# A transformer block with sparse attention, output projection and gated MLP

A Trainium2 kernel in Tile, and a series of changes to it. Each change is traced through the code, then its result is given.

The kernel loads and scales the input, splits operands into high and low float32r halves, and forms products on the tensor engine in PSUM banks of 512 fp32 columns. Attention runs as sixteen units of one kind, head group and query tile. Each unit's scores, softmax, scaling, transposes and value products are spread over the tensor, vector, scalar and Pool engines, with projection and output-projection work filling the gaps. `Plan.order` simulates these operations with modelled times, ranks and slot counts, and `emit` issues them in the resulting order, which `keep_in_program_order` holds. Tiles come from tagged slots of fixed number, and Tile adds the waits between engines from the accesses in emitted order.

## The inputs

The reference program's inputs, by name, type and shape:

~~~text
x: float32 [1, 512, 1024]
p: float32 [1, 1, 512, 256]
attn_pre_g: float32 [1, 1024]
w_in: float32 [1, 1024, 2072]
cmp_pe_k: float32 [1, 32, 64]
cmp_w1_k: float32 [1, 2048, 128]
cmp_w2_k: float32 [1, 128, 64]
cmp_pe_v: float32 [1, 32, 64]
cmp_w1_v: float32 [1, 2048, 128]
cmp_w2_v: float32 [1, 128, 64]
sinks: float32 [1, 8]
w_o: float32 [1, 1024, 1024]
attn_post_g: float32 [1, 1024]
mlp_pre_g: float32 [1, 1024]
w_gate_up: float32 [1, 1024, 5632]
conv_w: float32 [1, 3, 2816]
conv_b: float32 [1, 2816]
w_down: float32 [1, 2816, 1024]
mlp_post_g: float32 [1, 1024]
w_ple: float32 [1, 256, 1024]
w_ple_gate: float32 [1, 1024, 1024]
~~~

## The kernel

This version passes the check below. Parts that the changes do not touch are left out, as marked.

~~~python
from bisect import insort
from contextlib import contextmanager
import numpy as np
import concourse.bass as bass
import concourse.tile as tile
from concourse import mybir
F32 = mybir.dt.float32
F32R = mybir.dt.float32r
I32 = mybir.dt.int32
AF = mybir.ActivationFunctionType
ALU = mybir.AluOpType
P = 128
T = 512
D = 1024
KC = D // P
NFF = 22
NQT = T // P
HD = 64
NCMP = 32
EPS = 1e-6
BIG = 1e34
SLOPES = [float(np.float32(2.0 ** (-(h + 1) / 2.0))) for h in range(16)]
C_GPRE, C_GPOST, C_GMLP, C_GMPOST = 0, 8, 16, 24
C_CW = 32
C_CB = C_CW + 3 * NFF
C_SINK = C_CB + NFF
C_PEK = C_SINK + 8
C_PEV = C_PEK + 16
NCOL = C_PEV + 16
URGENT = -100000
FILL = 100000
LATE = 200000
SLOTS = {"u": 26, "kn": 4, "p": 6, "pt": 3, "tt": 2, "wh": 6}
YTAG = ["kn"] * 3 + ["tt"] + ["p"] * 2 + ["pt"] * 2 + ["u"] * 14
NPLAIN = 8
SEVEN = range(9, NFF)
DIRECT = 3
NB = 4
H = T // 2
HALF = [slice(h * H, (h + 1) * H) for h in range(2)]
TCARGS = dict(schedule_with_timeline_sim=True)
WARM = 9
EARLY = 5
PAIRS = 2
UNITS = 3
SHIFT = {("px", 2): 0.71, ("v", 4): 1.34, ("pm", 2): 3.07, ("t", 3): -0.58, ("lo", 2): 1.83, ("s", 3): 0.78,
         ("e", 3): -0.05, ("m", 4): 0.56, ("wl", 2): -0.54, ("ol", 3): -0.5, ("fe", 3): 1.38, ("oh", 2): -0.52,
         ("h", 3): 0.03, ("l", 3): 0.57}
ORDER = [(k, g, qt) for k in "ns" for g in range(2) for qt in (3, 0, 2, 1)]
PLE_PS = ["mm", "s", "mm", "s", "mm", "s", "o", "s"]
ETAG = ["pt", "u", "u", "u"]
LATE_PS = ["mm", "s", "mm", "s", "s", "mm", "s", "s"]
CYC = ["s", "o", "t", "t", "s", "mm", "s", "mm"]
class Plan:
    LAG = 0.17
    LAGPE = 0.33
    def __init__(self, rooms):
        self.rooms = rooms
        self.ops = {}
        self.users = {}
        self.busy = {p: [] for p in rooms}
    def held(self, room, token):
        self.users[token] = set()
        self.busy[room].append(token)
    def add(self, name, eng, us, rank, f, after=(), take=(), use=(), land=0.0, beside=None):
        assert name not in self.ops, name
        if rank < 100:
            rank += SHIFT.get((name[0], len(name)), 0.0)
        self.ops[name] = (eng, us, rank, f, [a for a in after if a], list(take), land, beside)
        for _, token in take:
            self.users.setdefault(token, set()).add(name)
        for token in use:
            self.users.setdefault(token, set()).add(name)
    def order(self, free):
        ops, done, out, rel = self.ops, {}, [], {}
        todo, uses, then, since, left = {}, {}, {}, {}, {}
        open_ = {t: set(u) for t, u in self.users.items()}
# ... lines 78 to 91 left out
        def ready(name):
            t, take = since[name], ops[name][5]
            for room in {r for r, _ in take}:
                k = sum(r == room for r, _ in take)
                ends = sorted(rel.get(x, never) for x in self.busy[room])
                over = len(ends) + k - self.rooms[room]
                if over > 0:
                    t = max(t, ends[over - 1])
            return t
        while len(out) < len(ops):
            best = None
            for eng, names in todo.items():
                pick, f = None, free.get(eng, 0.0)
                for name in names:
                    r = ready(name)
                    if r >= never:
                        continue
                    t = max(r, f, free.get(ops[name][7], 0.0))
                    if pick is None or t < pick[0] - 1e-9:
                        pick = (t, name)
                    if t <= f + 1e-9:
                        break
                if pick and (best is None or pick[0] < best[0] - 1e-9):
                    best = (*pick, eng)
            assert best, {e: n[:3] for e, n in todo.items()}
            t, name, eng = best
            op = ops[name]
            todo[eng].remove(name)
            free[eng] = t + op[1]
            if op[7]:
                free[op[7]] = t + op[1]
            done[name] = t + op[1] + op[6]
            out.append((t, name))
            for room, token in op[5]:
                self.busy[room] = [x for x in self.busy[room] if rel.get(x, never) > t] + [token]
            for token in uses.get(name, ()):
                open_[token].discard(name)
                if not open_[token]:
                    rel[token] = max(done[u] + (self.LAGPE if ops[u][0] == "PE" else self.LAG) for u in self.users[token])
            for n in then.get(name, ()):
                e = ops[n][0]
                since[n] = max(since[n], done[name] + (0.0 if e == eng else self.LAGPE if eng == "PE" else self.LAG))
                left[n] -= 1
                if not left[n]:
                    insort(todo.setdefault(e, []), n, key=rank)
        self.done = done
        return out
    def emit(self, **free):
        for _, name in self.order(free):
            self.ops[name][3]()
class Block:
    def __init__(self, tc, io, ctx):
# ... lines 144 to 147 left out
        self.cp = en(tc.tile_pool(name="const", bufs=1))
        self.up = en(tc.tile_pool(name="u", bufs=1))
        self.wrp = en(tc.tile_pool(name="wr", bufs=2))
        self.rp = en(tc.tile_pool(name="rb", bufs=2))
        self.sp = en(tc.tile_pool(name="s", bufs=4))
        self.tp = en(tc.tile_pool(name="tiny", bufs=2))
        self.dp = en(tc.tile_pool(name="away", bufs=1, space=bass.MemoryType.DRAM))
        self.pp = en(tc.tile_pool(name="ps", bufs=1, space=bass.MemoryType.PSUM))
# ... lines 156 to 161 left out
    def prio(self, base):
# ... lines 163 to 167 left out
        tc.cur_priority = keep
    def nm(self, s):
        self.n += 1
        return f"{self.phase}_{s}_{self.n}"
    def u(self, shape, dtype=F32, tag="u"):
        return self.up.tile(shape, dtype, tag=tag, name=self.nm("u"), bufs=SLOTS[tag])
    def s(self, shape, dtype=F32, tag="s"):
        return self.sp.tile(shape, dtype, tag=tag, name=self.nm("s"), bufs={"s": 4, "as": 2}[tag])
    def tiny(self, shape, tag, dtype=F32, bufs=2):
        return self.tp.tile(shape, dtype, tag=tag, name=self.nm(tag), bufs=bufs)
    def ps(self, tag):
        bufs = {"mm": 2, "s": 3, "t": 2, "o": 1}[tag]
        return self.pp.tile([P, T], F32, tag=tag, name=self.nm("ps" + tag), bufs=bufs)
    ROT = ["mm", "s", "t", "mm", "s", "t", "s", "o"]
    def weight(self, src, n=1024, hi_by="act", lo="dve", tag="wh", early=False, keep=False):
# ... lines 183 to 185 left out
        hi, lw = (self.up.tile([P, n], F32R, tag=t, name=self.nm("wh"), bufs=SLOTS[t]) for t in tags)
# ... lines 187 to 196 left out
    def raw(self, src, n=1024, tag="wr"):
        t = (self.wrp.tile([P, n], F32, tag="wr", name=self.nm("wr")) if tag == "wr" else self.u([P, n], F32, tag))
        self.nc.sync.dma_start(t, src)
        return t
# ... lines 201 to 209 left out
    def gemm_steps(self, ps, wt, xs, start=True, stop=True):
        n = len(xs)
        for i, x in enumerate(xs):
            self.mm3(ps, wt, i * P, x, start and i == 0, stop and i == n - 1)
            yield
    def gemm(self, *a, **k):
        for _ in self.gemm_steps(*a, **k):
            pass
    def rstd(self, acc, cname, copy=True):
        with self.prio(URGENT):
            y = self.rstd_col(acc, cname)
            return y, self.rstd_row(y, cname, copy)
    def rstd_col(self, acc, cname, tag="t"):
# ... lines 223 to 231 left out
        y = self.cp.tile([P, n], F32, name=cname + "c")
        nc.gpsimd.tensor_tensor(y, v, self.mhalf[:, 0:n], op=ALU.pow)
        return y
    def rstd_row(self, y, cname, copy=True, tag="t"):
# ... lines 236 to 243 left out
        rb = self.rp.tile([P, T], F32, tag="rb", name=cname + "b")
        nc.vector.tensor_copy(rb, pb)
        return rb
    def square_acc(self, acc, src, first, last=False, eng=None):
        nc = self.nc
        if first:
            nc.scalar.activation(acc, src, AF.Square)
        else:
            sq = self.s([P, src.shape[1]])
            nc.scalar.activation(sq, src, AF.Square)
            (eng or (nc.vector if last else nc.gpsimd)).tensor_add(acc, acc, sq)
    def load_late(self, dst, src):
        self.tc.keep_in_program_order(self.nc.sync.dma_start(dst, src))
    def move(self, dst, src):
        self.nc.sync.dma_start(dst.bitcast(F32), src.bitcast(F32))
    def consts(self):
        nc, cp = self.nc, self.cp
        self.cols = cp.tile([P, NCOL], F32, name="cols")
        nc.scalar.dma_start(self.cols, self.io["cols"])
        self.ones = cp.tile([P, 1], F32, name="ones")
        nc.gpsimd.memset(self.ones, 1.0)
        self.mhalf = cp.tile([P, NQT], F32, name="mhalf")
# ... lines 266 to 271 left out
        self.ident = cp.tile([P, P], F32, name="ident")
        nc.gpsimd.memset(self.ident, 1.0)
        nc.gpsimd.affine_select(out=self.ident, in_=self.ident, compare_op=ALU.is_equal, fill=0.0, base=0,
                                pattern=[[-1, P]], channel_multiplier=1)
    def col(self, i):
        return self.cols[:, i : i + 1]
    def bias_tables(self):
# ... lines 279 to 297 left out
        self.rowok = self.cp.tile([P, 1], F32, name="rowok")
        nc.gpsimd.affine_select(out=self.rowok, in_=self.ones, compare_op=ALU.is_ge, fill=0.0, base=-31,
                                pattern=[[0, 1]], channel_multiplier=1)
        self.nsink = self.cp.tile([P, 8], F32, name="nsink")
        nc.vector.tensor_scalar(self.nsink, self.cols[:, C_SINK : C_SINK + 8], -1.0, None, op0=ALU.mult)
        self.qscale = self.cp.tile([P, 8], F32, name="qscale")
# ... lines 304 to 306 left out
    def load_x(self):
# ... lines 308 to 314 left out
        for c in range(KC):
# ... lines 316 to 320 left out
            keep(nc.sync.dma_start(wr, self.io["wv"][c]))
            raws.append((xt, wr))
        def squares(c):
            if c == 0:
                keep(nc.scalar.activation(acc, raws[0][0], AF.Square))
            else:
                sq = self.s([P, T])
                keep(nc.scalar.activation(sq, raws[c][0], AF.Square))
                keep(nc.vector.tensor_add(acc, acc, sq))
        for c, (xt, wr) in enumerate(raws):
            g = self.u([P, 2, T], F32R)
            hi, lo = (self.u([P, 408], F32R, "wh") for _ in range(2))
            keep(nc.scalar.activation(g[:, 0, :], xt, AF.Copy, scale=self.col(C_GPRE + c)))
            if c == 0:
                keep(nc.vector.tensor_copy(hi, wr))
            else:
                keep(nc.scalar.activation(hi, wr, AF.Copy))
            keep(nc.vector.tensor_sub(lo, wr, hi.bitcast(F32)))
            keep(nc.vector.scalar_tensor_tensor(g[:, 1, :], xt, self.col(C_GPRE + c), g[:, 0, :].bitcast(F32),
                                                op0=ALU.mult, op1=ALU.subtract))
            self.wv.append((hi, lo))
            self.xg.append(g)
            if c > 0:
                squares(c - 1)
        squares(KC - 1)
        self.xacc = acc
    def v_natural(self):
        self.phase = "vnatural"
        nc = self.nc
        NV = 408
# ... lines 351 to 362 left out
        self.gate = self.cp.tile([P, NQT, 24], F32, name="gate")
# ... lines 364 to 375 left out
    def proj_weight(self, f, lo="dve"):
        return self.weight(self.io["win"][f], lo=lo)
# ... lines 378 to 390 left out
    def proj_q(self, wt, f):
# ... lines 392 to 397 left out
        self.q[f] = q
    def proj_k(self, wt, dst):
        t = yield from self.proj(wt)
        for g in range(2):
# ... lines 402 to 405 left out
    def compress_in(self, w, c_pe):
# ... lines 407 to 412 left out
        NX = 66
# ... lines 414 to 429 left out
    def compress(self, hi, lo, w1):
        self.phase = "compress"
        nc = self.nc
        NX = 66
# ... lines 434 to 446 left out
    def compress_hidden(self, rs):
        self.phase = "compress"
        nc = self.nc
        NX = 66
# ... lines 451 to 462 left out
    def first_q(self, f):
        self.phase = "projq"
        self.ordered = True
        for _ in self.proj_q(self.proj_weight(f), f):
            pass
        self.ordered = False
    def compress_out(self, hk, hv):
# ... lines 470 to 489 left out
        self.vc = self.cp.tile([P, 2, 2, HD], F32R, name="vc")
# ... lines 491 to 498 left out
        self.pair = [pair[:, i] for i in range(PAIRS)]
    def scale_rows(self, ap, col, gate=1.0):
        self.tc.keep_in_program_order(self.nc.gpsimd.tensor_scalar(ap, ap, col, gate, op0=ALU.mult, op1=ALU.mult))
    def score(self, o, lhs, kh, kl):
        keep = self.tc.keep_in_program_order
        keep(self.nc.tensor.matmul(o, lhs, kh, start=True, stop=False))
        keep(self.nc.tensor.matmul(o, lhs, kl, start=False, stop=True))
    def soft(self, dst, src, bias, slope, first, out):
        self.tc.keep_in_program_order(self.nc.vector.tensor_tensor_reduce(
            dst, src, bias, op0=ALU.add, op1=ALU.min, scale=slope, scalar=first, accum_out=out))
    def exp(self, p, nm, sm):
        self.tc.keep_in_program_order(self.nc.scalar.activation(p, p, AF.Exp, bias=nm, scale=-1.0, accum_out=sm))
    def plan_units(self, plan, qready):
# ... lines 512 to 519 left out
        for i, (kind, g, qt) in enumerate(units):
# ... lines 521 to 523 left out
            S, V = i - 1.0, float(i)
            def tile_p(r, u=u, kind=kind, qt=qt):
                n = (qt + 1) * P
                per = max(1, 1024 // (2 * n)) if kind == "n" else 4
# ... lines 528 to 541 left out
            def begin(f, phase=phase):
                def run():
                    self.phase = phase
                    f()
                return run
            op = lambda name, eng, us, rank, f, *rest, begin=begin, **kw: a(name, eng, us, rank, begin(f), *rest, **kw)
            if kind == "n":
                kh, kl = self.kn[g]
                n = (qt + 1) * P
                per = max(1, 1024 // (2 * n))
                slopes = SLOPES[8 + 4 * g : 12 + 4 * g]
                bias, cb = self.dist[:, T - n :], self.dist_c[:, qt, :]
                segs = {0: [(0, 160, 2)], 3: [(0, 256, 1), (NCMP, T, 1), (NCMP + T, T, 1)]}.get(
                    qt, [(0, NCMP + n, 1), (NCMP + T, n, 1)])
                for r in range(4):
                    x = S + r / 4
                    f = 2 * g + r // 2
                    def scores(r, b, seg, u=u, kh=kh, kl=kl, f=f, qt=qt, first=tile_p, small=small):
                        if b == 0:
                            if r == 0:
                                small()
                            first(r)
                        ps = u["ps", r, b] = self.ps("s")
                        k0, w, m = seg
                        if m == 1:
                            ks = [t.rearrange("p a n -> p (a n)")[:, k0 : k0 + w] for t in (kh, kl)]
                            o = ps[:, :w]
                        else:
                            ks = [t[:, :, k0 : k0 + w] for t in (kh, kl)]
                            o = ps[:, : 2 * w].rearrange("p (a n) -> p a n", a=2)
                        self.score(o, self.q[f][:, r % 2, qt * P : (qt + 1) * P], *ks)
                    for b, seg in enumerate(segs):
                        take = [("ps", ("ps", i, r, b))]
                        if b == 0:
                            take += [("p", ("p", i, r // per))] if r % per == 0 else []
                            take += [("un", ("un", i))] if r == 0 else []
                        op(("s", i, r, b), "PE", 2 * stream(seg[1] * seg[2]), x + 0.01 * b,
                           lambda r=r, b=b, seg=seg, scores=scores: scores(r, b, seg),
                           [qready.get(f), ("s", i, r, b - 1) if b else ("s", i, r - 1, 0) if r else None], take, [("q", f)])
                    where = {0: [(0, 0, NCMP), (0, NCMP, n), (0, 160, n)], 3: [(0, 0, NCMP), (1, 0, n), (2, 0, n)]}.get(
                        qt, [(0, 0, NCMP), (0, NCMP, n), (1, 0, n)])
                    for b, (sb, c0, w) in enumerate(where):
                        def soft(r=r, b=b, sb=sb, c0=c0, w=w, u=u, per=per, n=n, slope=slopes[r], bias=(cb if b == 0 else bias)):
                            dst = u["pc"][:, r, :] if b == 0 else u["pk", r // per][:, r % per, b - 1, :n]
                            self.soft(dst, u["ps", r, sb][:, c0 : c0 + w], bias, slope, 3e38, u["nm"][:, r, b : b + 1])
                        op(("m", i, r, b), "DVE", soft_us(w), x + 0.01 * (b == 2), soft, [("s", i, r, sb)], (), [("ps", i, r, sb)])
                        if b:
                            def ex(r=r, b=b, u=u, per=per, n=n):
                                self.exp(u["pk", r // per][:, r % per, b - 1, :n], u["nm"][:, r, b : b + 1], u["sm"][:, r, b : b + 1])
                            op(("e", i, r, b), "ACT", exp_us(n), x + 0.01 * (b == 2), ex, [("m", i, r, b)])
                    if r < 3:
                        op(("rc", i, r), "DVE", 0.08, x, lambda r=r, u=u: keep(
                            nc.vector.reciprocal(u["rc"][:, r, 1:3], u["sm"][:, r, 1:3])), [("e", i, r, 1), ("e", i, r, 2)])
                    else:
                        def px(u=u):
                            keep(nc.gpsimd.tensor_sub(u["pc"], u["pc"], u["nm"][:, :, 0:1].broadcast_to([P, 4, NCMP])))
                        op(("px", i), "POOL", 0.37, x, px, [("m", i, rr, 0) for rr in range(4)])
                        op(("pe", i), "ACT", 0.2, x + 0.05, lambda u=u: keep(
                            nc.scalar.activation(u["pc"], u["pc"], AF.Exp, scale=-1.0)), [("px", i)])
# ... lines 601 to 604 left out
                    for b in range(2):
                        def scale(r=r, b=b, u=u, per=per, n=n, h=4 * g + r, qt=qt):
                            c = 3 * h + b + 1
                            self.scale_rows(u["pk", r // per][:, r % per, b, :n], u["rc"][:, r, b + 1 : b + 2],
                                            self.gate[:, qt, c : c + 1])
                        op(("g", i, r, b), "POOL", 0.30 + 0.00085 * n, x + 0.01 * b, scale, [("rc", i, r)])
                def gates(u=u, g=g, qt=qt):
                    gc = u["gc"] = self.tiny([P, 4], "gc")
                    gates = self.gate[:, qt, 12 * g : 12 * g + 12].rearrange("p (r b) -> p r b", b=3)[:, :, 0]
                    keep(nc.gpsimd.tensor_mul(gc, u["rc"][:, :, 0], gates))
                    if qt == 0:
                        self.scale_rows(gc, self.rowok)
# ... lines 617 to 620 left out
            else:
# ... lines 622 to 627 left out
                for r in range(4):
                    x = S + r / 4
                    f = 4 + 2 * g + r // 2
                    def scores(r=r, u=u, f=f, g=g, qt=qt, k0=k0, n=n, kh=kh, kl=kl, first=tile_p, small=small):
                        if r == 0:
                            small()
                            first(0)
                        if r % 2 == 0:
                            u["ps", r // 2] = self.ps("s")
                        self.score(u["ps", r // 2][:, r % 2 * 256 : r % 2 * 256 + 256],
                                   self.q[f][:, r % 2, qt * P : (qt + 1) * P], kh[:, g, k0 : k0 + 256], kl[:, g, k0 : k0 + 256])
# ... lines 639 to 642 left out
                    if r == 0:
                        op(("pn", i), "POOL", 0.12, x, lambda u=u, n=n, ns=ns: keep(
                            nc.gpsimd.tensor_copy(u["pk", 0][:, :, n], ns)), [("s", i, 0)])
                    def soft(r=r, u=u, n=n, b0=b0, ns=ns, slope=SLOPES[4 * g + r]):
                        self.soft(u["pk", 0][:, r, :n], u["ps", r // 2][:, r % 2 * 256 : r % 2 * 256 + n],
                                  self.dist_w[:, b0:], slope, ns[:, r : r + 1], u["nm"][:, r : r + 1])
# ... lines 649 to 659 left out
            for j, (b, kb) in enumerate(blocks):
# ... lines 661 to 665 left out
                v = v.rearrange("p a d -> p (a d)")
                def turn(j=j, b=b, kb=kb, u=u, per=per, kind=kind):
                    pt = u["pt", j] = self.ps("t")
                    if b == 2:
# ... lines 670 to 677 left out
                def high(j=j, u=u):
                    t = u["t", j] = self.u([P, 2, T], F32R, "pt")
                    keep(nc.scalar.activation(t[:, 0, :], u["pt", j], AF.Copy))
                def low(j=j, u=u):
                    t = u["t", j]
                    keep(nc.vector.tensor_sub(t[:, 1, :], u["pt", j], t[:, 0, :].bitcast(F32)))
                def product(part, j=j, u=u, v=v):
                    start = "po" not in u
                    if start:
                        u["po"] = self.ps("o")
                    u["left"] -= 1
                    keep(nc.tensor.matmul(u["po"], v, u["t", j][:, part, :], start=start, stop=u["left"] == 0))
                def place(r, low, t):
                    a = 32 * r if not low else (32 * r + 64) % P
                    return t[a : a + 32, r // 2, r % 2 * P : r % 2 * P + P]
                def high_c(r, j=j, u=u, i=i, place=place):
                    t = self.pair[i % PAIRS]
                    keep(nc.scalar.activation(place(r, False, t), u["pt", j][32 * r : 32 * r + 32, :P], AF.Copy))
                def low_c(r, j=j, u=u, i=i, place=place):
                    t = self.pair[i % PAIRS]
                    keep(nc.vector.tensor_sub(place(r, True, t), u["pt", j][32 * r : 32 * r + 32, :P], place(r, False, t).bitcast(F32)))
                def product_c(j=j, u=u, i=i, v=v):
                    u["left"] -= 1
                    for k in range(2):
                        keep(nc.tensor.matmul(u["po"][:, k * 2 * P : k * 2 * P + 2 * P], v, self.pair[i % PAIRS][:, k, :], start=False,
                                              stop=u["left"] == 0 and k == 1))
# ... lines 704 to 723 left out
            def out_up(u=u):
                u["up"] = self.s([P, T], F32, "as")
                keep(nc.scalar.activation(u["up"][0:64, :], u["po"][64:128, :], AF.Copy))
            def out_add(e, u=u):
                if e == 0:
                    u["of"] = self.s([P, 2, P], F32, "as")
                pr = u["po"][0:64, :].rearrange("p (c e q) -> p c e q", c=2, e=2)
                ur = u["up"][0:64, :].rearrange("p (c e q) -> p c e q", c=2, e=2)
                keep(nc.vector.tensor_add(u["of"][e * 64 : e * 64 + 64], pr[:, :, e, :], ur[:, :, e, :]))
            def out_high(u=u, k=k, qt=qt):
                if self.mixt[k] is None:
                    self.mixt[k] = [self.u([P, 2, T], F32R) for _ in range(2)]
                keep(nc.scalar.activation(self.mixt[k][0][:, :, qt * P : (qt + 1) * P], u["of"], AF.Copy))
            def out_low(u=u, k=k, qt=qt):
                d = [m[:, :, qt * P : (qt + 1) * P] for m in self.mixt[k]]
                keep(nc.gpsimd.tensor_sub(d[1], u["of"], d[0].bitcast(F32)))
# ... lines 740 to 752 left out
    def plan_projections(self, plan, order, due, given):
# ... lines 754 to 756 left out
        for n, f in enumerate(order):
            z = {"w": given.get(f)}
            rank = 1000 + 10 * n
            def load(f=f, z=z):
                z["raw"] = self.wrp.tile([P, D], F32, tag="wr", name=self.nm("wr"))
                keep(nc.sync.dma_start(z["raw"], io["win"][f]))
            def high(z=z):
                z["w"] = [self.u([P, D], F32R, "wh") for _ in range(2)]
                keep(nc.scalar.activation(z["w"][0], z["raw"], AF.Copy))
            def low(z=z):
                keep(nc.gpsimd.tensor_sub(z["w"][1], z["raw"], z["w"][0].bitcast(F32)))
            def step(c, z=z):
                self.phase = "fill"
                if c == 0:
                    z["ps"] = self.ps("mm")
                self.mm3(z["ps"], z["w"], c * P, self.xg[c], c == 0, c == KC - 1, keep=True)
            def finish(part, f=f, z=z):
# ... lines 774 to 784 left out
                else:
                    keep(nc.gpsimd.tensor_sub(z["t"][:, 1, :], z["v"], z["t"][:, 0, :].bitcast(F32)))
            def move(m, f=f, z=z):
                t = z["t"]
                if f == 8:
                    g, part, half = m // 4, m // 2 % 2, m % 2
                    d, x = self.ks[part][half * 64 : half * 64 + 64, g, :], t[g * 64 : g * 64 + 64, part, :]
                else:
                    if m == 0:
                        self.q[f] = self.u([P, 2, T], F32R)
                    half, part = ((0, 0), (0, 1), (1, 1), (1, 0))[m]
                    d = self.q[f][m % 2 * 64 : m % 2 * 64 + 64, half, :]
                    x = t[half * 64 : half * 64 + 64, part, :]
                keep(nc.sync.dma_start(d.bitcast(F32), x.bitcast(F32)))
# ... lines 799 to 802 left out
            else:
                a(("w", f), "SP", 1.5, rank - 100, load, (), [("wr", ("raw", f))], land=2.0)
                a(("wh", f), "ACT", 0.95, 0.9 * n - 1.5, high, [("w", f)], [("wh", ("wh", f)), ("wh", ("wl", f))], [("raw", f)])
                a(("wl", f), "POOL", 2.35, 0.9 * n - 1.3, low, [("wh", f)], (), [("raw", f)])
            for c in range(KC):
                last = c == KC - 1
                a(("f", f, c), "PE", 3 * 0.227, rank + c, lambda c=c, step=step: step(c), [("f", f, c - 1) if c else None if f in given else ("wl", f)],
                  [] if c else [("mm", ("mm", f))], [("wh", f), ("wl", f), ("mm", f)] + ([("xg", j) for j in range(KC)] if last else []))
            for part, (eng, us) in enumerate((("DVE", 0.66), ("ACT", 0.52), ("POOL", 1.25))):
                a(("fe", f, part), eng, us, due[f], lambda part=part, finish=finish: finish(part),
                  [("fe", f, part - 1) if part else ("f", f, KC - 1)],
                  [[("s", ("fv", f))], [("tt", ("ft", f))], []][part],
                  [[("mm", f), ("fv", f)], [("fv", f), ("ft", f)], [("fv", f), ("ft", f)]][part])
            for m in range(moves):
                a(("fm", f, m), "SP", 0.5, rank - 50, lambda m=m, move=move: move(m), [("fe", f, 2), ("fm", f, m - 1) if m else None],
                  [("u", ("q", f))] if m == 0 and f != 8 else [], [("ft", f)], land=1.8)
            ready[f] = ("fm", f, moves - 1)
        return ready
    def plan_out(self, plan, mixed):
        nc, io, a = self.nc, self.io, plan.add
        keep = self.tc.keep_in_program_order
        self.mo = []
        self.x1 = []
        z = {}
        def load(c, half):
            t = z["raw", c, half] = self.wrp.tile([P, 4 * P], F32, tag="wr", name=self.nm("wr"))
            keep(nc.sync.dma_start(t, io["wo"][c][:, half * 4 * P : half * 4 * P + 4 * P]))
        def high(c, half, tag):
            t = z["w", c, half] = [self.u([P, 4 * P], F32R, tag) for _ in range(2)]
            keep(nc.scalar.activation(t[0], z["raw", c, half], AF.Copy))
        def low(c, half, eng):
            hi, lo = z["w", c, half]
            keep(eng.tensor_sub(lo, z["raw", c, half], hi.bitcast(F32)))
        def step(c, half, k, first, last, tag):
            self.phase = "fill" if half == 0 else "outproj"
            if k == first:
# ... lines 839 to 853 left out
        def square(c):
            m = self.mo[c // 2][:, c % 2, :]
            d = z["sq", c] = self.s([P, T])
            keep(nc.scalar.activation(d, m, AF.Square))
        def total(c):
            keep((nc.vector if c > 5 else nc.gpsimd).tensor_add(z["sq", 0], z["sq", 0], z["sq", c]))
        for c in range(KC):
            for half in range(2):
                rank = 2000 + 1000 * half + 10 * c
                tag = "tt" if half and c == 0 else "wh"
                a(("ow", c, half), "SP", 0.8, 1000 + 10 * c if c < 3 and not half else rank - 100,
                  lambda c=c, half=half: load(c, half), (), [("wr", ("oraw", c, half))], land=2.0)
                wt = [("owt", c, half, i) for i in range(2)]
                a(("oh", c, half), "ACT", 0.53, (9.5, 12.2)[half] + 0.5 * c, lambda c=c, half=half, tag=tag: high(c, half, tag),
                  [("ow", c, half)], [(tag, t) for t in wt], [("oraw", c, half)])
                a(("ol", c, half), *(("DVE", 0.61) if half else ("POOL", 1.24)), (9.6, 12.3)[half] + 0.5 * c,
                  lambda c=c, half=half: low(c, half, nc.vector if half else nc.gpsimd), [("oh", c, half)], (), [("oraw", c, half)], beside="POOL" if half else None)
                groups = [range(4, 8)] if half else [range(0, 2), range(2, 4)] if c < EARLY else [range(0, 4)]
                for ks in groups:
                    first, last = ks[0], ks[-1]
                    ps = (LATE_PS if half else ["mm"] * KC)[c]
                    for k in ks:
                        prev = ("op", c, k - 1) if k % 4 else ("ol", c, half)
                        a(("op", c, k), "PE", 3 * 0.227, rank + k + (500 if first == 2 else 0), lambda c=c, half=half, k=k, first=first, last=last, ps=ps:
                          step(c, half, k, first, last, ps), [prev, *mixed[k // 2]],
                          [({"s": "ps"}.get(ps, ps), ("ops", c, first))] if k == first else [], [*wt, ("ops", c, first)])
                    prev = ("oe", c, 2) if ("oe", c, 2) in plan.ops else ("oe", c, 0)
                    a(("oe", c, first), *(("DVE", 0.69) if first else ("ACT", 0.48)), 12.0 if first == 0 else 13.0 if first == 2 else 17.0,
                      lambda c=c, first=first: out(c, first), [("op", c, last), prev if first else ("oe", c - 1, 0) if c else None],
                      [("u", ("mo", c))] if first == 0 and c % 2 == 0 else [], [("ops", c, first)])
# ... lines 884 to 891 left out
    def plan_norm(self, plan, z):
# ... lines 893 to 896 left out
        at = slice
        def op(name, eng, us, rank, f, *rest, **kw):
            def run():
                self.phase = phase
                f()
            a(name, eng, us, rank, run, *rest, **kw)
        def load(key, src, room):
            t = self.wrp.tile([P, D], F32, tag="wr", name=self.nm("wr")) if room == "wr" else self.u([P, D], F32, room)
            z["raw", key] = t
            if len(src.shape) == 3:
                t = t.rearrange("p (a t) -> p a t", a=2)
            keep(nc.sync.dma_start(t, src))
        def high(key, tags):
            z["w", key] = [self.u([P, D], F32R, t) for t in tags]
            keep(nc.scalar.activation(z["w", key][0], z["raw", key], AF.Copy))
        def low(key, eng):
            keep(eng.tensor_sub(z["w", key][1], z["raw", key], z["w", key][0].bitcast(F32)))
        end = ("s", len(ORDER) - 1, 0)
        parts = [("pT", io["pT"], "u", ("kn", "kn"), 15.0), ("ple0", io["wple"][0], "u", ("kn", "p"), 15.2),
                 ("ple1", io["wple"][1], "u", ("kn", "p"), 15.4)]
        parts += [(f"up{i}", io["gu"][i], "wr", tags, 16.5 + 0.2 * i)
                  for i, tags in enumerate((("wh", "wh"), ("wh", "wh"), ("tt", "tt"), ("u", "u")))]
        for n, (key, src, room, tags, rank) in enumerate(parts):
            early = room == "u"
            op(("ld", key), "SP", 1.6, 2880 + n if early else 3000 + n, lambda key=key, src=src, room=room: load(key, src, room),
               [("oh", len(ORDER) - 4)] if early else [("ow", KC - 1, 1)], [(room, ("raw", key))], land=2.2)
            op(("hi", key), "ACT", 0.95, rank, lambda key=key, tags=tags: high(key, tags), [("ld", key), end],
               [(t, ("w", key, i)) for i, t in enumerate(("P" if t == "pt" else t) for t in tags)], [("raw", key)])
            op(("lo", key), "DVE", 1.135, rank + 0.1, lambda key=key: low(key, nc.vector), [("hi", key)], (), [("raw", key)], beside="POOL")
        def back(j):
            self.x1.append(self.u([P, 2, T], F32, "p"))
            keep(nc.sync.dma_start(self.x1[j], io["xT"][:, 2 * j : 2 * j + 2, :]))
        for j in range(4):
            op(("x1", j), "SP", 1.6, 3100 + j, lambda j=j: back(j), [end, ("x1", j - 1) if j else None], [("p", ("x1", j))], land=2.2)
            plan.users["x1", j].add("end")
        e = [None] * 4
        def ple(i):
            ps = z["ple", i] = self.ps(PLE_PS[i])
            wh, wl = z["w", f"ple{i // 4}"]
            xh, xl = z["w", "pT"]
            for k in range(2):
                c, x = at((i % 4 * 2 + k) * P, (i % 4 * 2 + k) * P + P), at(k * T, k * T + T)
                r = mm(ps, wh[:, c], xh[:, x], start=k == 0, stop=False)
                keep(r)
                mm(ps, wl[:, c], xh[:, x], start=False, stop=False)
                mm(ps, wh[:, c], xl[:, x], start=False, stop=k == 1)
        def ple_out(i):
            if i % 2 == 0:
                e[i // 2] = self.u([P, 2, T], F32, ETAG[i // 2])
            keep(nc.scalar.activation(e[i // 2][:, i % 2, :], z["ple", i], AF.Copy))
        for i in range(KC):
# ... lines 948 to 952 left out
            if i % 2:
                op(("ea", i // 2), "SP", 0.8, 3200, lambda j=i // 2: self.e.append(self.away(e[j])),
                   [("pe2", i), ("ea", i // 2 - 1) if i > 1 else None], (), [("e", i // 2)], land=3.0)
        def col():
            z["col"] = self.ps("t")
            for tb in range(NQT):
                keep(mm(z["col"][:, tb : tb + 1], z["sq", 0][:, tb * P : tb * P + P], self.ones, start=True, stop=True))
        def mean():
            z["mean"] = self.tiny([P, NQT], "rv")
            keep(nc.vector.tensor_scalar(z["mean"], z["col"][:, 0:NQT], 1.0 / D, EPS, op0=ALU.mult, op1=ALU.add))
        def root():
            z["root"] = self.cp.tile([P, NQT], F32, name="r2c")
            keep(nc.gpsimd.tensor_tensor(z["root"], z["mean"], self.mhalf[:, 0:NQT], op=ALU.pow))
        def row():
            z["row"] = self.ps("t")
            for tb in range(NQT):
                keep(nc.tensor.transpose(z["row"][:, tb * P : tb * P + P], z["root"][:, tb : tb + 1].broadcast_to([P, P]), self.ident))
# ... lines 970 to 973 left out
        def n1(c):
            m = self.mo[c // 2][:, c % 2, :]
            keep(nc.vector.scalar_tensor_tensor(m, m, self.col(C_GPOST + c), z["row"], op0=ALU.mult, op1=ALU.mult))
        def n2(c):
            x = self.x1[c // 2][:, c % 2, :]
            keep(nc.vector.tensor_add(x, x, self.mo[c // 2][:, c % 2, :]))
        def nh(c):
            self.h2.append(self.u([P, 2, T], F32R))
            keep(nc.scalar.activation(self.h2[c][:, 0, :], self.x1[c // 2][:, c % 2, :], AF.Copy, scale=self.col(C_GMLP + c)))
        def nl(c):
            h = self.h2[c]
            keep(nc.vector.scalar_tensor_tensor(h[:, 1, :], self.x1[c // 2][:, c % 2, :], self.col(C_GMLP + c),
                                                h[:, 0, :].bitcast(F32), op0=ALU.mult, op1=ALU.subtract))
        def nq(c):
            keep(nc.scalar.activation(self.mo[c // 2][:, c % 2, :], self.x1[c // 2][:, c % 2, :], AF.Square))
        def total(i, j):
            keep(nc.vector.tensor_add(self.mo[i], self.mo[i], self.mo[j]))
        def last():
            self.acc3 = self.s([P, T])
            keep(nc.vector.tensor_add(self.acc3, self.mo[0][:, 0, :], self.mo[0][:, 1, :]))
# ... lines 994 to 1021 left out
    def attention(self):
# ... lines 1023 to 1073 left out
        plan.emit(PE=0.0, SP=-8.0, DVE=2.0, ACT=1.0, POOL=-1.0)
    def norm_half(self, h, r, g, mo, x1, hs):
        nc = self.nc
        keep = self.tc.keep_in_program_order
# ... lines 1078 to 1092 left out
    def away(self, t):
        d = self.dp.tile(list(t.shape), F32, tag=self.nm("away"), name=self.nm("away"))
        self.nc.sync.dma_start(d, t)
        return d
    def back(self, d, tag):
        t = self.u(list(d.shape), F32, tag)
        self.nc.sync.dma_start(t, d)
        return t
    def conv_gelu(self, j):
# ... lines 1102 to 1109 left out
        return c0
    def split_y(self, j, c0):
        nc = self.nc
        y = self.u([P, 2, T], F32R, YTAG[j])
        nc.scalar.activation(y[:, 0, :], c0, AF.Copy)
        nc.vector.tensor_sub(y[:, 1, :], c0, y[:, 0, :].bitcast(F32))
        self.y.append(y)
    def finish_y(self, j, c0, u):
        nc = self.nc
        if j < DIRECT:
# ... lines 1120 to 1123 left out
    def y_room(self, j):
        i = (j - DIRECT) % 2
        if i == 0:
            self.yf.append(self.u([P, 2, T], F32))
        return self.yf[-1][:, i, :]
    def mlp_tile(self, j, pa, pu):
        nc = self.nc
        nc.vector.tensor_mul(self.am[j % 2][:, 2:], pa, self.r3)
        c0 = self.conv_gelu(j)
        nc.gpsimd.tensor_mul(c0, c0, self.r3)
        self.finish_y(j, c0, pu)
    def token_sums(self):
        nc = self.nc
        Q = KC // 2
# ... lines 1138 to 1160 left out
    def up_rest(self, pending):
# ... lines 1162 to 1166 left out
        Q, W = KC // 2, D // 2
# ... lines 1168 to 1176 left out
        def bank():
            self.nps += 1
            return self.ps(CYC[(self.nps - 1) % 8])
        def load(j):
            w[j] = x = {"m": []}
            for i in range(2):
                t = self.u([P, D], F32, "tt") if i else self.wrp.tile([P, D], F32, tag="wr", name=self.nm("wr"))
                keep(nc.sync.dma_start(t, io["gu"][2 * j + i]))
                x["m"].append(t)
        def high(j, k, src, tags):
            hi, lo = (self.u([P, D], F32R, t) for t in tags)
            w[j][k] = (hi, lo, src)
            keep(act.activation(hi, src, AF.Copy))
        def low(j, k):
            hi, lo, src = w[j][k]
            keep(sub(lo, src, hi.bitcast(F32)))
# ... lines 1193 to 1205 left out
        def last_high(j):
            w[j]["x"] = x = self.u([P, 2, W], F32R, "wh")
            keep(act.activation(x[:, 0, :], w[j]["m"][1][:, W:], AF.Copy))
        def last_low(j):
            x = w[j]["x"]
            keep(sub(x[:, 1, :], w[j]["m"][1][:, W:], x[:, 0, :].bitcast(F32)))
# ... lines 1212 to 1230 left out
        def evict(j, n):
            z = st[j]
            a = self.am[j % 2]
            if n == 0:
                z["s"] = self.sp.tile([P, H], F32, tag="s1", name=self.nm("s1"), bufs=2)
# ... lines 1236 to 1245 left out
        def plain(j, i):
            ps = bank()
            st[j]["p"].append(ps)
            self.ordered = True
            self.gemm(ps, w[j][i][:2], self.hn)
            self.ordered = False
# ... lines 1252 to 1271 left out
        G = 1.44
# ... lines 1273 to 1325 left out
    def mlp_up(self):
# ... lines 1327 to 1333 left out
        ROT = self.ROT
# ... lines 1335 to 1366 left out
    def mlp_down(self):
# ... lines 1368 to 1391 left out
        raw = self.raw(io["wpg"][3])
        def last(h, js, ps):
            for j in js:
                self.mm3(ps, wts[j // 8], j % 8 * P, self.y[j][:, :, HALF[h]], j == 0, j == NFF - 1, keep=True)
# ... lines 1396 to 1430 left out
    def gate_half(self, h, cs):
        for k in cs:
            for i in range(NB):
                self.mm3(self.pss[i][:, HALF[h]], self.pgw[i], k * P, self.x2[k][:, :, HALF[h]], k == 0, k == KC - 1,
                         keep=True)
# ... lines 1436 to 1459 left out
def build(tc, io):
    from contextlib import ExitStack
    with ExitStack() as ctx:
        Block(tc, io, ctx).run()
def tiles(w):
    k, f = w.shape
    return np.ascontiguousarray(w.reshape(k // P, P, f // P, P).transpose(2, 1, 0, 3).reshape(f // P, P, k))
# ... lines 1467 to 1492 left out
def kernel(**inputs):
# ... lines 1494 to 1498 left out
    for name, a in data.items():
        arrays[f"in_{name}_dram"] = a
        io[name] = nc.dram_tensor(f"in_{name}_dram", a.shape, mybir.dt.from_np(a.dtype), kind="ExternalInput").ap()
    io["out"] = nc.dram_tensor("out_0_dram", (D, T), F32, kind="ExternalOutput").ap()
# ... lines 1503 to 1507 left out
~~~

## The check

Each version is built for the chip and then run in the instruction-level simulator with its race detector on. The run must end, and the outputs must be finite and agree with the reference within bounds. A version can fail by a data race (a PSUM bank conflict among them), a semaphore race, a deadlock, NaN or inf, wrong values, a read of memory that it has not written, or a refusal by the build. The simulator fills memory that was never written with NaN and refuses most reads of bytes that still belong to an earlier tile. Tile gives a tile its slot at its first write; tiles of one tag take their slots in the order in which the code first writes them, while other ready work may be reordered; a deadlock over slots is found when the kernel is built.

## Change 1, to the kernel above

~~~diff
--- before.py
+++ after.py
@@ -42,10 +42,9 @@
 WARM = 9
 EARLY = 5
 PAIRS = 2
+THIRD = (NCMP + 2 * T) // 3
 UNITS = 3
-SHIFT = {("px", 2): 0.71, ("v", 4): 1.34, ("pm", 2): 3.07, ("t", 3): -0.58, ("lo", 2): 1.83, ("s", 3): 0.78,
-         ("e", 3): -0.05, ("m", 4): 0.56, ("wl", 2): -0.54, ("ol", 3): -0.5, ("fe", 3): 1.38, ("oh", 2): -0.52,
-         ("h", 3): 0.03, ("l", 3): 0.57}
+SHIFT = {}
 ORDER = [(k, g, qt) for k in "ns" for g in range(2) for qt in (3, 0, 2, 1)]
 PLE_PS = ["mm", "s", "mm", "s", "mm", "s", "o", "s"]
 ETAG = ["pt", "u", "u", "u"]
@@ -551,7 +550,7 @@
                 per = max(1, 1024 // (2 * n))
                 slopes = SLOPES[8 + 4 * g : 12 + 4 * g]
                 bias, cb = self.dist[:, T - n :], self.dist_c[:, qt, :]
-                segs = {0: [(0, 160, 2)], 3: [(0, 256, 1), (NCMP, T, 1), (NCMP + T, T, 1)]}.get(
+                segs = {0: [(0, 160, 2)], 3: [(k * THIRD, THIRD, 1) for k in range(3)]}.get(
                     qt, [(0, NCMP + n, 1), (NCMP + T, n, 1)])
                 for r in range(4):
                     x = S + r / 4
@@ -578,13 +577,24 @@
                         op(("s", i, r, b), "PE", 2 * stream(seg[1] * seg[2]), x + 0.01 * b,
                            lambda r=r, b=b, seg=seg, scores=scores: scores(r, b, seg),
                            [qready.get(f), ("s", i, r, b - 1) if b else ("s", i, r - 1, 0) if r else None], take, [("q", f)])
-                    where = {0: [(0, 0, NCMP), (0, NCMP, n), (0, 160, n)], 3: [(0, 0, NCMP), (1, 0, n), (2, 0, n)]}.get(
-                        qt, [(0, 0, NCMP), (0, NCMP, n), (1, 0, n)])
-                    for b, (sb, c0, w) in enumerate(where):
-                        def soft(r=r, b=b, sb=sb, c0=c0, w=w, u=u, per=per, n=n, slope=slopes[r], bias=(cb if b == 0 else bias)):
-                            dst = u["pc"][:, r, :] if b == 0 else u["pk", r // per][:, r % per, b - 1, :n]
-                            self.soft(dst, u["ps", r, sb][:, c0 : c0 + w], bias, slope, 3e38, u["nm"][:, r, b : b + 1])
-                        op(("m", i, r, b), "DVE", soft_us(w), x + 0.01 * (b == 2), soft, [("s", i, r, sb)], (), [("ps", i, r, sb)])
+                    where = {0: [[(0, 0, NCMP)], [(0, NCMP, n)], [(0, 160, n)]],
+                             3: [[(0, 0, NCMP)], [(0, NCMP, THIRD - NCMP), (1, 0, T + NCMP - THIRD)],
+                                 [(1, T + NCMP - THIRD, 2 * THIRD - T - NCMP), (2, 0, THIRD)]]}.get(
+                        qt, [[(0, 0, NCMP)], [(0, NCMP, n)], [(1, 0, n)]])
+                    for b, pieces in enumerate(where):
+                        d0 = 0
+                        for e, (sb, c0, w) in enumerate(pieces):
+                            last = e == len(pieces) - 1
+                            def soft(r=r, b=b, sb=sb, c0=c0, w=w, u=u, per=per, e=e, d0=d0, last=last, slope=slopes[r],
+                                     bias=(cb if b == 0 else bias)):
+                                dst = u["pc"][:, r, :] if b == 0 else u["pk", r // per][:, r % per, b - 1, d0 : d0 + w]
+                                if not last:
+                                    u["nt", b] = self.tiny([P, 1], f"nt{b}")
+                                self.soft(dst, u["ps", r, sb][:, c0 : c0 + w], bias[:, d0 : d0 + w], slope, u["nt", b] if e else 3e38,
+                                          u["nm"][:, r, b : b + 1] if last else u["nt", b])
+                            op(("m" if last else "n", i, r, b), "DVE", soft_us(w), x + 0.01 * (b == 2), soft,
+                               [("s", i, r, sb), ("n", i, r, b) if e else None], (), [("ps", i, r, sb)])
+                            d0 += w
                         if b:
                             def ex(r=r, b=b, u=u, per=per, n=n):
                                 self.exp(u["pk", r // per][:, r % per, b - 1, :n], u["nm"][:, r, b : b + 1], u["sm"][:, r, b : b + 1])
~~~

The change empties `SHIFT` and scores the `qt == 3` units in three equal segments of `THIRD` columns, with branches that span two segments reduced in two pieces through `u["nt", b]`. Two things are to be checked: whether the pieces in `where` cover each branch's columns exactly once, and whether `u["nt", b]` still holds the same head's first-piece minimum when that head's second piece reads it.

`THIRD` is (32 + 1024) // 3 = 352, and 3 × 352 = 1056 covers the 32 columns of branch 0 and two branches of 512. Segment `b` fills columns 0 to 351 of its bank from key column 352 × `b`. Branch 0 takes 0 to 31 of segment 0. Branch 1 takes 32 to 351 there and 0 to 191 of segment 1: 320 + 192 = 512. Branch 2 takes 192 to 351 and all of segment 2: 160 + 352 = 512. `d0` advances destination and `bias` by the same widths, so each column is read once.

`("n", i, r, b)` binds `u["nt", b]`, and `("m", i, r, b)` waits for it. Head `r + 1` rebinds the name only after scores that need an `"s"` bank. Of these there are three, and head `r`'s lower-ranked segments take them first. A bank returns once its users are emitted, so by then `("m", i, r, b)` is out or already listed on DVE. It is ready sooner and, with `SHIFT` empty, ranked 0.25 lower, so `order` picks it first and the minimum is still its own. Elsewhere an empty `SHIFT` reorders operations whose waits are already emitted, and `order` passes over one whose slots are taken.

Verdict: it passes the check.

Result: the version passed the check.

## Change 2, on top of change 1

~~~diff
--- before.py
+++ after.py
@@ -44,7 +44,9 @@
 PAIRS = 2
 THIRD = (NCMP + 2 * T) // 3
 UNITS = 3
-SHIFT = {}
+SHIFT = {("l", 4): 0.88, ("pe2", 2): -4.0, ("v", 4): 1.95, ("oe", 3): -1.52, ("e", 3): 1.52, ("s", 4): -0.33,
+         ("pm", 2): 1.91, ("pn", 2): -0.47, ("g", 4): 1.14, ("oh", 2): 0.97, ("fe", 3): 0.12, ("rc", 3): -1.18,
+         ("gc", 2): 1.04, ("m", 4): 0.11, ("n", 4): -2.1}
 ORDER = [(k, g, qt) for k in "ns" for g in range(2) for qt in (3, 0, 2, 1)]
 PLE_PS = ["mm", "s", "mm", "s", "mm", "s", "o", "s"]
 ETAG = ["pt", "u", "u", "u"]
@@ -339,7 +341,7 @@
                                                 op0=ALU.mult, op1=ALU.subtract))
             self.wv.append((hi, lo))
             self.xg.append(g)
-            if c > 0:
+            if c > 1:
                 squares(c - 1)
         squares(KC - 1)
         self.xacc = acc
~~~

The change fills `SHIFT` with new rank offsets, among them one for the `("n", i, r, b)` operations, and calls `squares(c - 1)` in the `load_x` loop only when `c > 1`. Two things are to be checked: whether `acc` is first written by `squares(0)` before anything is added to it, and whether `u["nt", b]` keeps one head's minimum until that head's last piece reads it.

`squares(c)` has two arms. For `c == 0` the scalar engine writes `acc` by `AF.Square`. For any other `c` it squares into `sq`, and `tensor_add(acc, acc, sq)` on the vector engine reads `acc` and writes it back. The loop runs `c` from 0 to 7. Under `if c > 1:` it makes no call at 0 or 1, calls `squares(1)` at 2, and goes on to `squares(6)` at 7; `squares(KC - 1)` follows with 7. The argument 0 never occurs. The arm that writes `acc` without reading it is therefore dead, and the first operation on `acc` is the addition for chunk 1, which takes `acc` as an input.

`("n", i, r, b)` makes `u["nt", b]`, and `("m", i, r, b)` lists that operation among its waits. All of this belongs to the attention plan, which works on the projections of `self.xg`, the tiles this loop is still making.

The run stops earlier, in the load phase: the vector engine reads an accumulator tile that has had no write. On a chip the sum would start from leftover bytes and would lack chunk 0 as well.

Verdict: it reads memory that it has not written, or goes out of bounds.

Result: the version read memory that it had not written, or went out of bounds.

~~~text
RuntimeError: Attempt to read data for sbuf tensor loadx_s_3_99 (id: 11) accessed memory that's uninitialized
~~~

## Change 3, on top of change 1

This one passes the check and is taken as given; later changes start from it.

~~~diff
--- before.py
+++ after.py
@@ -44,7 +44,9 @@
 PAIRS = 2
 THIRD = (NCMP + 2 * T) // 3
 UNITS = 3
-SHIFT = {}
+SHIFT = {("l", 4): 0.88, ("pe2", 2): -4.0, ("v", 4): 1.95, ("oe", 3): -1.52, ("e", 3): 1.52, ("s", 4): -0.33,
+         ("pm", 2): 1.91, ("pn", 2): -0.47, ("g", 4): 1.14, ("oh", 2): 0.97, ("fe", 3): 0.12, ("rc", 3): -1.18,
+         ("gc", 2): 1.04, ("m", 4): 0.11, ("n", 4): -2.1}
 ORDER = [(k, g, qt) for k in "ns" for g in range(2) for qt in (3, 0, 2, 1)]
 PLE_PS = ["mm", "s", "mm", "s", "mm", "s", "o", "s"]
 ETAG = ["pt", "u", "u", "u"]
@@ -329,17 +331,19 @@
         for c, (xt, wr) in enumerate(raws):
             g = self.u([P, 2, T], F32R)
             hi, lo = (self.u([P, 408], F32R, "wh") for _ in range(2))
-            keep(nc.scalar.activation(g[:, 0, :], xt, AF.Copy, scale=self.col(C_GPRE + c)))
             if c == 0:
+                squares(0)
+                keep(nc.vector.tensor_scalar(g[:, 0, :], xt, self.col(C_GPRE), None, op0=ALU.mult))
                 keep(nc.vector.tensor_copy(hi, wr))
             else:
+                keep(nc.scalar.activation(g[:, 0, :], xt, AF.Copy, scale=self.col(C_GPRE + c)))
                 keep(nc.scalar.activation(hi, wr, AF.Copy))
             keep(nc.vector.tensor_sub(lo, wr, hi.bitcast(F32)))
             keep(nc.vector.scalar_tensor_tensor(g[:, 1, :], xt, self.col(C_GPRE + c), g[:, 0, :].bitcast(F32),
                                                 op0=ALU.mult, op1=ALU.subtract))
             self.wv.append((hi, lo))
             self.xg.append(g)
-            if c > 0:
+            if c > 1:
                 squares(c - 1)
         squares(KC - 1)
         self.xacc = acc
~~~

## Change 4, on top of change 3

~~~diff
--- before.py
+++ after.py
@@ -554,7 +554,7 @@
                 per = max(1, 1024 // (2 * n))
                 slopes = SLOPES[8 + 4 * g : 12 + 4 * g]
                 bias, cb = self.dist[:, T - n :], self.dist_c[:, qt, :]
-                segs = {0: [(0, 160, 2)], 3: [(k * THIRD, THIRD, 1) for k in range(3)]}.get(
+                segs = {0: [(0, 160, 2)], 3: [(0, 256, 1), (NCMP, T, 1), (NCMP + T, T, 1)]}.get(
                     qt, [(0, NCMP + n, 1), (NCMP + T, n, 1)])
                 for r in range(4):
                     x = S + r / 4
~~~

The change restores the `qt == 3` entry of `segs` to segments of 256, `T` and `T` columns, and keeps `where` and `SHIFT` unchanged. Two things are to be checked: whether `u["nt", b]` keeps a head's minimum until that head's last piece reads it, and whether the columns each piece takes from `u["ps", r, sb]` were written by that segment for the same keys.

`("n", i, r, b)` creates `u["nt", b]` by `self.tiny([P, 1], f"nt{b}")` and writes it through `accum_out`. `("m", i, r, b)` lists that `n` among its waits, so a head's last piece is emitted behind its own first piece. The number carried can be no better than the columns the first piece reduced.

Those columns come from `where`, which still counts in `THIRD` = 352. For branch 1 the first piece takes 320 columns of `u["ps", r, 0]` from column `NCMP`, that is 32 to 351. The restored segment `(0, 256, 1)` makes `scores` write only `ps[:, :256]`. Columns 256 to 351, 96 of them, get no write in this tile. Segments 1 and 2 are 512 wide, so their pieces stay inside written columns, but with shifted keys: 32 onward in place of 352, and 544 in place of 704.

The bank is one of three under tag `"s"`, and it had tiles before attention. In the first unit, with `qt` 3, the vector engine's `("n", 0, 0, 1)` reads those 96 columns while they still belong to the earlier tile. The simulator refuses the read before any shifted key can show as a wrong output; on a chip stale scores would enter the softmax.

Verdict: it reads memory that it has not written, or goes out of bounds.

Result: the version read memory that it had not written, or went out of bounds.

~~~text
RuntimeError: Attempt to read data for psum tensor nsa_pss_162_831 (id: 20) accessed memory that's potentially conflicting with
  - vnatural_pss_47_206 (line 181, 
~~~
